# A change to a kernel

A Trainium2 kernel in Tile. Each change is traced through the code before it is run; then its result is given, and at the end why.

## The inputs

From the reference program:

~~~python
D_MODEL = 1024
BATCH = 1
SEQ = 256
DEPTH = 2
PLE_DIM = 256
MIX_WIDTH = 256
N_BRANCH = 4
S5_WIDTH = MIX_WIDTH
S5_GROUP = 16
S5_GROUPS = S5_WIDTH // S5_GROUP
S5_STATE = 64
MLA_HEADS = 4
MLA_NOPE = 64
MLA_ROPE = 32
MLA_V = 64
MLA_Q_LORA = 192
MLA_KV_LORA = 128
Q_BLOCK = 128
HG_HEADS = 4
HG_K = 64
HG_V = 64
HG_CHUNK = 16
RET_HEADS = 4
RET_K = 64
RET_V = 64
RET_CHUNK = 64
D_FF = 3584
N_EXPERTS = 8
TOP_K = 2
D_FF_EXPERT = 3584
MOE_BLOCK = 128
N_DENSE = (DEPTH + 1) // 2
N_MOE = DEPTH // 2
ROPE_BASE = 10000.0
EPS = 1e-5
NEG_INF = -1e30
ALPHA = (2 * DEPTH) ** 0.25
BETA = (8 * DEPTH) ** -0.25
IN_SPLITS = (S5_WIDTH, MLA_Q_LORA, MLA_KV_LORA, MLA_ROPE,
             HG_HEADS * HG_K, HG_HEADS * HG_K, HG_HEADS * HG_V, HG_HEADS * HG_V,
             RET_HEADS * RET_K, RET_HEADS * RET_K, RET_HEADS * RET_V, RET_HEADS * RET_V,
             N_BRANCH * D_MODEL)
D_IN = sum(IN_SPLITS)
kernel_name = 'hybrid_gated_s5_mla_hgrn2_retnet_deepnorm'
~~~

The reference program's inputs, by name, type and shape:

~~~text
x: float32 [1, 256, 1024]
p: float32 [2, 1, 256, 256]
positions: int32 [1, 256]
w_in: float32 [2, 1024, 6752]
s5_a_re: float32 [2, 16, 64]
s5_a_im: float32 [2, 16, 64]
s5_log_dt: float32 [2, 16]
s5_b_re: float32 [2, 16, 64, 16]
s5_b_im: float32 [2, 16, 64, 16]
s5_c_re: float32 [2, 16, 16, 64]
s5_c_im: float32 [2, 16, 16, 64]
s5_d: float32 [2, 256]
s5_w_glu: float32 [2, 256, 256]
mla_q_norm: float32 [2, 192]
mla_kv_norm: float32 [2, 128]
mla_w_uq: float32 [2, 192, 384]
mla_w_ukv: float32 [2, 128, 512]
hg_lb_raw: float32 [2, 256]
hg_norm: float32 [2, 256]
ret_gn_g: float32 [2, 256]
ret_gn_b: float32 [2, 256]
w_branch: float32 [2, 4, 256, 1024]
w_o: float32 [2, 1024, 1024]
ln1_g: float32 [2, 1024]
ln1_b: float32 [2, 1024]
ff_w_gate: float32 [1, 1024, 3584]
ff_w_up: float32 [1, 1024, 3584]
ff_w_down: float32 [1, 3584, 1024]
moe_router: float32 [1, 1024, 8]
moe_w_gate: float32 [1, 8, 1024, 3584]
moe_w_up: float32 [1, 8, 1024, 3584]
moe_w_down: float32 [1, 8, 3584, 1024]
ple_w_gate: float32 [2, 1024, 1024]
ple_w_proj: float32 [2, 256, 1024]
ln2_g: float32 [2, 1024]
ln2_b: float32 [2, 1024]
~~~

## The kernel

This version passes the check below. Parts that the changes do not touch are left out, as marked.

~~~python
import math
from contextlib import ExitStack
import numpy as np
import concourse.bass as bass
import concourse.tile as tile
from concourse import mybir
from concourse._compat import with_exitstack
F32 = mybir.dt.float32
F32R = mybir.dt.float32r
I32 = mybir.dt.int32
U8 = mybir.dt.uint8
U32 = mybir.dt.uint32
# ... lines 13 to 16 left out
P = 128
T = 256
NT = 2
D = 1024
KD = D // P
DEPTH = 2
DIN = 6752
FF = 3584
NE = 8
# ... lines 26 to 29 left out
C_E = 0
# ... lines 31 to 42 left out
def const_blocks():
# ... lines 44 to 48 left out
    lg = np.log(1.0 - 2.0 ** (-5.0 - np.arange(4.0)))
# ... lines 50 to 82 left out
def tile_trunk(ctx, tc, x, p, positions, w_in, s5_a_re, s5_a_im, s5_log_dt, s5_b_re, s5_b_im, s5_c_re, s5_c_im,
# ... lines 84 to 88 left out
    V, G_, S, PE = nc.vector, nc.gpsimd, nc.scalar, nc.tensor
# ... lines 90 to 92 left out
    wp = ctx.enter_context(tc.tile_pool(name="wp", bufs=1))
    act = ctx.enter_context(tc.tile_pool(name="act", bufs=1))
    sm = ctx.enter_context(tc.tile_pool(name="sm", bufs=4))
    drp = ctx.enter_context(tc.tile_pool(name="drp", bufs=1, space=bass.MemoryType.DRAM))
    ph = {}
# ... lines 98 to 101 left out
    V.memset(sm.tile([P, PAD], F32, tag="pad", bufs=1, name="smpad"), 0.0)
# ... lines 103 to 108 left out
    class Stream:
# ... lines 110 to 125 left out
                raw = slot[0].tile([P, src.shape[1], src.shape[2]], F32, tag=slot[1], bufs=slot[2], name="raw")
# ... lines 127 to 137 left out
        def widen(self, slots):
            self.pair = [q for q in self.pair if q[0][0] is wp] + [(q, None) for q in slots]
        def ahead(self, upto=None):
            while self.split < len(self.pieces):
                if self.split in self.marks:
                    self.pair = self.marks.pop(self.split)
                if self.split >= (self.used + len(self.pair) if upto is None else upto):
                    return
                key, b, (r, c), last = self.pieces[self.split]
                src = self.raws[b][0][:, r, c]
                slot = self.pair.pop(0)
                self.pair.append(slot)
                shape = [P, src.shape[1], src.shape[2]]
                n = shape[1] * shape[2]
                if n <= 1024:
                    both = slot[0][0].tile([P, 2] + shape[1:], F32R, tag=slot[0][1], bufs=slot[0][2], name="wparts")
                    hi, lo = both[:, 0], both[:, 1]
                else:
                    hi, lo = (q[0].tile(shape, F32R, tag=q[1], bufs=q[2], name="w" + t) for q, t in zip(slot, ("hi", "lo")))
                S.activation(hi, src, AF.Copy)
                V.tensor_tensor(lo, src, hi.bitcast(F32), op=OP.subtract)
                self.parts[self.split] = (hi, lo)
                self.split += 1
                if last:
                    self.free.append(self.raws.pop(b)[1])
                    self.load()
# ... lines 164 to 169 left out
        def mark(self, key, slots):
            n = next(n for n in range(self.split, len(self.pieces)) if self.pieces[n][0] == key)
            self.marks[n] = slots
    RAW_BUFS, HL_BUFS, MORE_BUFS = 3, 3, 11
    T2, Y_BUFS, DENSE_MORE = 12, 2, 4
    OWN = (wp, "pair", HL_BUFS), None
    ws = Stream()
# ... lines 177 to 179 left out
    side = []
# ... lines 181 to 200 left out
    def mm3(o, ah, al, bh, bl, start, stop):
        PE.matmul(o, ah, bh, start=start, stop=False)
        PE.matmul(o, ah, bl, start=False, stop=False)
        PE.matmul(o, al, bh, start=False, stop=stop)
# ... lines 205 to 210 left out
    def load_x(i):
        t = act.tile([P, NT, D], F32, tag="x", bufs=1, name="xt")
        for tt in range(NT):
            nc.sync.dma_start(t[:, tt, :], (x[0] if i == 0 else x_mid)[tt * P:(tt + 1) * P, :])
        return t
    mix_pool = tc.tile_pool(name="mixc", bufs=1, side="right")
    mixc = mix_pool.__enter__()
# ... lines 218 to 222 left out
    ident = cst[:, C_E:C_E + P]
# ... lines 224 to 271 left out
    def setup(ready, pad):
# ... lines 273 to 275 left out
        PE.transpose(cps[:, 0:P], stg, ident)
# ... lines 277 to 290 left out
        for tt in range(NT):
# ... lines 292 to 310 left out
        S.activation(rcos, angr, AF.Sin, scale=0.5)
        S.activation(stab, thr, AF.Sin)
        S.activation(hh, thr, AF.Sin, scale=0.5)
# ... lines 314 to 327 left out
        V.tensor_scalar(ctab, hh, 1.0, None, op0=OP.add)
# ... lines 329 to 339 left out
        V.tensor_tensor(near, zc, z, op=OP.is_equal)
# ... lines 341 to 343 left out
        V.tensor_scalar(mag, em, 1.0, None, op0=OP.add)
# ... lines 345 to 393 left out
    def s5_setup(i, s5, pad, bank, turn):
# ... lines 395 to 398 left out
        b0, b1, u, v = (bb[:, n] for n in range(4))
        nc.sync.dma_start(b0, dr(s5_b_re, i * 16384, [[16, P], [2048, 8], [1, 16]]))
        nc.sync.dma_start(b1, dr(s5_b_im, i * 16384, [[16, P], [2048, 8], [1, 16]]))
# ... lines 402 to 404 left out
        for o, (x0, x1), op in ((0, (b0, b1), OP.subtract), (1, (b1, b0), OP.add)):
# ... lines 406 to 440 left out
        for n, c1 in enumerate(c1s):
            cp = bank("cp")
            for h in range(2):
                PE.transpose(cp[:, h * P:(h + 1) * P], c1[:, h].rearrange("p g s -> p (g s)"), ident)
            cx = pad[:, 256 * n:256 * n + 256].rearrange("p (g c) -> p g c", g=8)
            S.copy(cx.rearrange("p g c -> p (g c)"), cp[:, 0:256])
# ... lines 447 to 451 left out
        for r in range(2):
            yield from turn()
            for h in range(2):
                tp = bank("vtp")
                for g in range(4):
                    PE.transpose(tp[:, g * P:(g + 1) * P], s5v[r][:, 4 * h + g].rearrange("p r c -> p (r c)"), ident)
                S.copy(vt[r][:, 4 * h:4 * h + 4, :].rearrange("p g s -> p (g s)"), tp)
# ... lines 459 to 476 left out
        S.copy(kr, kp[:, 0:256])
# ... lines 478 to 480 left out
        for b2 in range(2):
            tb = bank("tb")
            for b in range(2):
                bb = 2 * b2 + b
                PE.matmul(tb[:, 256 * b:256 * b + 256], cst[:, C_E + 32 * (3 - bb):C_E + 32 * (3 - bb) + P], kr,
                          start=True, stop=True)
            S.copy(toep[:, :, 2 * b2:2 * b2 + 2, :], tb.rearrange("p (b g c) -> p g b c", b=2, g=8))
        s5.update(q=s5q, vt=vt, toep=toep, dec=dec, c=rtc[:, gs, :], s=rts[:, gs, :], d=d_col(i))
    def split_out(hi, lo, src, scale=None):
        if scale is None:
            S.activation(hi, src, AF.Copy)
            V.tensor_sub(lo, src, hi.bitcast(F32))
        else:
            S.activation(hi, src, AF.Copy, scale=scale)
            V.scalar_tensor_tensor(lo, src, scale, hi.bitcast(F32), op0=OP.mult, op1=OP.subtract)
    def new_parts():
        return [act.tile([P, KD, T], F32R, tag=t, bufs=1, name=t) for t in ("xh", "xl")]
    def turn_half(src, tt, h, hi):
        at = slice(4 * h, 4 * h + 4), slice(tt * P, tt * P + P)
        tp = ax_bank("xtp")
        for k in range(4):
            PE.transpose(tp[:, k * P:(k + 1) * P], src[:, tt, (4 * h + k) * P:(4 * h + k + 1) * P], ident)
# ... lines 503 to 519 left out
    def normalize(src, tt, mv, gb, dst=None, halves=(0, 1)):
# ... lines 521 to 525 left out
    def gain_rows(g_d, b_d, i, slot):
        if slot:
            t = slot[0].tile([P, 2, D], F32, tag=slot[1], bufs=slot[2], name="gb")
            gb = [[t[:, n, 512 * h:512 * h + 512] for h in range(2)] for n in range(2)]
        else:
            t = [ph["more"][0].tile([P, 2, 512], F32, tag="ye", bufs=2, name="gb") for _ in range(2)]
            gb = [[q[:, h, :] for h in range(2)] for q in t]
        for n, src in enumerate((g_d, b_d)):
            for h in range(2):
                nc.sync.dma_start(gb[n][h], dr(src, i * D + 512 * h, [[0, P], [1, 512]]))
        return gb
    def proj_tok(hi, lo, key, n, name, pieces=4, by_tile=False, only=False):
        begun = ph.pop("begun", None)
        banks = begun[0] if begun else [mm_bank(name) for _ in range(NT)]
        def products(q, tt, w):
            tsl = slice(tt * P, tt * P + P)
            for r in range(2):
                kk = 2 * q + r
                mm3(banks[tt][:, :n], hi[:, kk, tsl], lo[:, kk, tsl], w[0][:, r, :], w[1][:, r, :], kk == 0, kk == KD - 1)
        q0 = 0
        if by_tile:
            q0 = 3
            w = begun[1] if begun else [ws.take(*key, q // 2, further=q == 0) for q in range(q0)]
# ... lines 549 to 557 left out
        for q in range(q0, pieces):
            w = ws.take(*key, q // 2)
# ... lines 560 to 564 left out
    def proj_feat(hi, lo, key, nf, name):
        banks = [mm_bank(name) for _ in range(nf // 2)]
        per = 8 // nf
        for q in range(KD // per):
            wh, wl = ws.take(*key, q // 2)
            for r in range(per):
                kk = per * q + r
                for f in range(nf):
                    o = banks[f // 2][:, (f % 2) * T:(f % 2 + 1) * T]
                    fs = slice(f * P, f * P + P)
                    mm3(o, wh[:, r, fs], wl[:, r, fs], hi[:, kk, :], lo[:, kk, :],
                        kk == 0 and f % 2 == 0, kk == KD - 1 and f % 2 == 1)
            if q < KD // per - 1:
# ... lines 578 to 585 left out
    def y_parts(name):
        pool, tag, n = (ph["pool"], "y", ph["y"]) if ph["y"] else (ph["tmp"], "t2", ph["t2"])
        return [pool.tile([P, 2, T], F32R, tag=tag + (q if ph["y"] else ""), bufs=n, name=name + q) for q in "hl"]
    f2 = lambda t: t.rearrange("p (f t) -> p f t", f=2)
    def s5_mixer(i, up, s5, res):
# ... lines 591 to 608 left out
        wr, wi = tmp("wr"), tmp("wi")
        V.tensor_tensor_scan(wr, dec, za, 0.0, op0=OP.mult, op1=OP.add)
        yield 1
        V.tensor_tensor_scan(wi, dec, zc_, 0.0, op0=OP.mult, op1=OP.add)
# ... lines 613 to 615 left out
        wr3, wi3 = g8(wr), g8(wi)
# ... lines 617 to 635 left out
        V.tensor_scalar(y2, y2, 0.044715, 1.0, op0=OP.mult, op1=OP.add)
        V.tensor_mul(y2, y2, ya)
        S.activation(y2, y2, AF.Tanh, scale=math.sqrt(2.0 / math.pi))
        yield 1
        V.scalar_tensor_tensor(ya, y2, 1.0, ya, op0=OP.add, op1=OP.mult)
# ... lines 641 to 658 left out
        S.activation(sg, zps, AF.Tanh, scale=0.5)
# ... lines 660 to 663 left out
        split_out(hi.rearrange("p f t -> p (f t)"), lo.rearrange("p f t -> p (f t)"), sg, 0.5)
        res[0] = (hi, lo)
    def s5_input(ups):
        up = tmp("up", [P, 8, 64])
        for b in range(4):
            for q in range(4):
                dst = up[32 * b:32 * b + 32, q::4, :]
                src = ups[32 * q:32 * q + 32, :].rearrange("p (j a b) -> p j a b", j=2, b=4)[:, :, :, b]
                if (b + q) % 2:
                    S.copy(dst, src)
# ... lines 674 to 676 left out
    def tok_to_y(src, name, scale=None):
        tp = ax_bank(name)
        for f in range(2):
            for tt in range(NT):
                PE.transpose(tp[:, f * T + tt * P:f * T + tt * P + P], src[:, tt, f * P:f * P + P], ident)
        hi, lo = y_parts(name)
        split_out(hi.rearrange("p f t -> p (f t)"), lo.rearrange("p f t -> p (f t)"), tp, scale)
# ... lines 684 to 690 left out
        S.activation(t, ps_ap, AF.Tanh, scale=0.5)
        o = ph["tmp"].tile([P, 256], F32, tag="gate", bufs=4, name=name + "g")
        V.scalar_tensor_tensor(o, t, 1.0, ps_ap, op0=OP.add, op1=OP.mult)
        return o
    def hgrn_in(i, qps, fps):
        own = act.tile([P, 4, 512], F32, tag="pr", bufs=1, name="hg")
# ... lines 697 to 700 left out
        S.activation(th_, qps, AF.Tanh, scale=0.5)
        over = tmp("over")
        V.scalar_tensor_tensor(over, fps, -1.0, xm, op0=OP.mult, op1=OP.subtract)
        V.scalar_tensor_tensor(q, th_, 1.0, qps, op0=OP.add, op1=OP.mult)
        S.activation(e, xm, AF.Exp)
        l1, l2 = tmp("l1"), tmp("l2")
        S.activation(l1, e, AF.Ln, bias=1.0)
        for f in range(2):
            fs = slice(f * T, f * T + T)
# ... lines 710 to 713 left out
        for f in range(2):
            fs = slice(f * T, f * T + T)
# ... lines 716 to 730 left out
    def hgrn_mixer(i, q, k, pm, sm_, late, res):
# ... lines 732 to 734 left out
        idb = ident[:, None, :].to_broadcast([P, 4, P])
# ... lines 736 to 739 left out
        for j in range(8):
# ... lines 741 to 762 left out
            else:
                bk = heads_scores(f2(X), f2(X), (T0,), (T1,), "hgo")
                off = [ph["tmp"].tile([P, 2, P], F32, tag="O%d" % h, bufs=1, name="hgO%d" % h) for h in range(2)]
                for h in range(2):
                    S.copy(off[h].rearrange("p l t -> p (l t)"), bk[h][:, 0:256])
# ... lines 768 to 776 left out
        S.copy(ob, o)
        for tt in range(NT):
# ... lines 779 to 786 left out
        for tt in range(NT):
# ... lines 788 to 805 left out
        V.tensor_tensor(vw(a), src, cos, op=OP.mult)
        V.tensor_tensor(vw(b), src, sin, op=OP.mult)
# ... lines 808 to 811 left out
        for tt in range(NT):
# ... lines 813 to 818 left out
    def ret_mixer(i, rs, late, res):
        yield 2
        rT = ph["tmp"].tile([P, 4, T], F32, tag="t4", bufs=ph["t4"], name="rT")
        for tt in range(NT):
            tp = ax_bank("rtp")
            for c in range(4):
                PE.transpose(tp[:, c * P:(c + 1) * P], rs[tt][:, c * P:(c + 1) * P], ident)
            S.copy(rT[:, :, tt * P:(tt + 1) * P], tp.rearrange("p (c t) -> p c t", c=4))
# ... lines 827 to 847 left out
        V.tensor_reduce(mu, o8, axis=AX.X, op=OP.add)
# ... lines 849 to 854 left out
        for tt in range(NT):
# ... lines 856 to 863 left out
        for tt in range(NT):
# ... lines 865 to 870 left out
    def mla_mixer(i, cn, res):
# ... lines 872 to 879 left out
        for tt in range(NT):
# ... lines 881 to 886 left out
        for tt in range(NT):
# ... lines 888 to 891 left out
        for tt in range(NT):
# ... lines 893 to 896 left out
        for tt in range(NT):
            PE.transpose(ta[:, tt * P:tt * P + P], cn[:, tt, 0:128], ident)
            PE.transpose(ta[:, T + tt * P:T + tt * P + P], cn[:, tt, 192:320], ident)
            PE.transpose(tb[0:64, tt * P:tt * P + P], cn[:, tt, 128:192], ident)
        cT = t3("cT", [P, 3, T])
        S.activation(cT[:, 0, :], ta[:, 0:T], AF.Copy, scale=qg_col(i)[0])
        S.activation(cT[:, 2, :], ta[:, T:2 * T], AF.Copy, scale=kvg_col(i))
        V.tensor_scalar(cT[0:64, 1, :], tb[0:64, 0:T], qg_col(i)[1], None, op0=OP.mult)
# ... lines 905 to 907 left out
        for tt in range(NT):
# ... lines 909 to 913 left out
            S.copy(qs[:, tt, :, 0:64], q4[:, :, 0:64])
# ... lines 915 to 919 left out
        for tt in range(NT):
# ... lines 921 to 923 left out
            S.copy(ks[:, tt, :, 0:64], k4[:, :, 0:64])
            G_.tensor_copy(ks[:, tt, :, 64:96], kpe[:, tt, None, :].to_broadcast([P, 4, 32]))
            S.copy(vs[:, tt, :].rearrange("p (h d) -> p h d", h=4), k4[:, :, 64:128])
        yield 1
        qT = ph["tmp"].tile([P, 4, T], F32, tag="t4", bufs=ph["t4"], name="mqT")
        kT = ph["tmp"].tile([P, 4, T], F32, tag="t4", bufs=ph["t4"], name="mkT")
        for src, dst in ((qs, qT), (ks, kT)):
            for tt in range(NT):
                tp = ax_bank("mtp")
                for h in range(4):
                    PE.transpose(tp[0:96, h * P:(h + 1) * P], src[:, tt, h, :], ident)
                S.copy(dst[0:96, :, tt * P:tt * P + P], tp[0:96, :].rearrange("p (h t) -> p h t", h=4))
# ... lines 936 to 941 left out
        for tt, hs in units:
# ... lines 943 to 948 left out
            mk = mcol(C_ATT + T - n, n)
# ... lines 950 to 957 left out
        for (tt, hs), sc in zip(units, scs):
            wt = tmp("mwt")
            tp = ax_bank("mwp")
            for c in range(4):
                PE.transpose(tp[:, c * P:(c + 1) * P], sc[:, c * P:(c + 1) * P], ident)
            S.copy(wt, tp)
            yield 1
            o = ax_bank("mo")
            for c, h in enumerate(hs):
                for kt in range(tt + 1):
                    PE.matmul(o[:, 64 * c:64 * c + 64], wt[:, (c * (tt + 1) + kt) * P:(c * (tt + 1) + kt + 1) * P],
                              vs[:, kt, 64 * h:64 * h + 64], start=kt == 0, stop=kt == tt)
            m = len(hs)
            S.copy(ob[:, tt * 256 + 64 * hs[0]:tt * 256 + 64 * hs[0] + 64 * m], o[:, 0:64 * m])
        rv = rs.rearrange("p a h -> p (a h)")
        V.reciprocal(rv, rv)
        o8 = ob.rearrange("p (a d) -> p a d", a=8)
        V.tensor_tensor(o8, o8, rv[:, :, None].to_broadcast([P, 8, 64]), op=OP.mult)
        yield 1
# ... lines 977 to 983 stand in the diff
        for e in units:
            for j in range(7):
                for nm, w in (("fg", wg), ("fu", wu)):
                    for h in range(2):
                        add((nm, e, j, h), r_in(w, e, 4 * h, 4, 512 * j, 512), halves(4, 2))
                if last:
                    plan_down(add, wd, r_out, *last)
                last = e, j
        plan_down(add, wd, r_out, *last)
    STEPS = (2, 2, 2, 1)
    def plan_experts(add, units, wg, wu, wd, r_in, r_out, per=1):
        last = None
        of = lambda r: (r,) if per > 1 else ()
        def down():
            e, j = last
            for c in range(4 * j, 4 * j + 2 * STEPS[j]):
                for r in range(per):
                    add(("fd", e, c) + of(r), r_out(wd, e, 2 * c + r, 2 // per), [(ALL, ALL)])
        for e in units:
            for j, n in enumerate(STEPS):
                k = 4 // n
                for nm, w in (("fg", wg), ("fu", wu)):
                    for q in range(KD // k):
# ... lines 1007 to 1009 left out
                if last:
                    down()
                last = e, j
        down()
    def plan_down(add, wd, r_out, e, j):
        for c in range(2):
            add(("fd", e, j, c), r_out(wd, e, 4 * j + 2 * c, 2, 0, D), halves(2, 1))
    def down_rows(t, r0, c, n):
        return dr(t, (r0 + 512 * (c // 4) + c % 4) * D, [[4 * D, P], [D, n], [1, D]])
    def plan(i):
        def win(key, c0, n, per):
            a = 4 if n > 256 else 8
            for b in range(KD // a):
                ws.add((key, i, b), rows(w_in, i * D + a * b * P, a, c0, n, DIN), halves(a, per))
        def gate(n, h):
            win(("g", n, h), 2656 + n * D + 512 * h, 512, 2)
        def branch(n):
            ws.add(("br", n, i), rows(w_branch, (i * 4 + n) * 256, 2, 0, D, D), [(ALL, slice(0, 512)), (ALL, slice(512, D))])
        def ple(c):
            ws.add(("pg", i, c), rows(ple_w_gate, i * D, 8, 256 * c, 256, D), halves(8, 4))
        cols_ = {"ig": (1120, 512, 2), "qf": (608, 512, 2), "u": (0, 256, 4), "c": (256, 352, 2), "qk": (1632, 512, 2),
                 "vg": (2144, 512, 2)}
        for q in SEQ[i]:
# ... lines 1033 to 1038 left out
        for c in range(4):
            ws.add(("wo", i, c), rows(w_o, i * D + 2 * c * P, 2, 0, D, D), halves(2, 1))
        ws.add(("pp", i), rows(ple_w_proj, i * 256, 2, 0, D, D), [(ALL, slice(0, 512)), (ALL, slice(512, D))])
# ... lines 1042 to 1044 left out
        if i % 2 == 0:
            plan_ffn(ws.add, [0], ff_w_gate, ff_w_up, ff_w_down,
                     lambda w, e, r, k, c, n: rows(w, l * D + r * P, k, c, n, FF),
                     lambda w, e, r, k, c, n: rows(w, l * FF + r * P, k, c, n, D))
        else:
            plan_experts(ws.add, range(NE), moe_w_gate, moe_w_up, moe_w_down,
                     lambda w, e, r, k, c, n: rows(w, (l * NE + e) * D + r * P, k, c, n, FF),
                     lambda w, e, c, n: down_rows(w, (l * NE + e) * FF, c, n))
    def mixers(i, xh, xl, s5, ready, end):
        res, hl, rl = {}, {}, {}
# ... lines 1055 to 1058 left out
        def val_gate(key, late, by_tile=False):
            b = proj_tok(xh, xl, key, 512, "pvg", by_tile=by_tile)
            v = tmp("hv", [P, NT, 256])
            g = []
            for tt in range(NT):
                S.copy(v[:, tt, :], b[tt][:, 0:256])
# ... lines 1065 to 1069 left out
        def sec_ig():
            val_gate(("ig", i), hl, True)
        def sec_qf():
            qf = proj_feat(xh, xl, ("qf", i), 4, "pqf")
            while "lb" not in ready:
                step_side(first_)
            gens[2] = start_side(hgrn_mixer(i, *hgrn_in(i, qf[0], qf[1]), hl, res))
            pump()
        def sec_u():
            u = proj_feat(xh, xl, ("u", i), 2, "pu")
            gens[0] = start_side(s5_mixer(i, s5_input(u[0]), s5, res))
            pump()
        def sec_c():
            c = proj_tok(xh, xl, ("c", i), 352, "pc")
            cs = ph["tmp"].tile([P, NT, 352], F32, tag="cs", bufs=1, name="cs")
            for tt in range(NT):
                S.copy(cs[:, tt, :], c[tt][:, 0:352])
            gens[1] = start_side(mla_mixer(i, cs, res))
            pump()
        def sec_qk():
            qk = proj_tok(xh, xl, ("qk", i), 512, "pqk")
# ... lines 1091 to 1096 left out
        def gates(n, h):
            pool, tag = ((ph["pool"], "thg"), (act, "pr"), (act, "x"), (act, "pr"))[ORDER.index(n)]
            if h == 0:
                thg[n] = pool.tile([P, KD, T], F32, tag=tag, bufs=1, name="thg")
            if tag == "x" and first_:
                drain_side(first_, "S5 matrices")
            g = proj_feat(xh, xl, (("g", n, h), i), 4, "pgt")
# ... lines 1104 to 1111 left out
        def branch(n, first=False, last=False):
# ... lines 1113 to 1115 left out
            if last:
                parts.extend(new_parts())
            for h in range(2):
                wh, wl = ws.take("br", n, i)
                for b in range(2):
                    o = mm_bank("pbr")
                    for f in range(2):
                        fs = slice((2 * b + f) * P, (2 * b + f + 1) * P)
                        for kk in range(2):
                            mm3(o[:, f * T:(f + 1) * T], wh[:, kk, fs], wl[:, kk, fs], y[0][:, kk, :], y[1][:, kk, :],
                                kk == 0 and f == 0, kk == 1 and f == 1)
                    tv, av = flat(thg[n], 2 * h + b), flat(thg[ORDER[0]], 2 * h + b)
                    V.scalar_tensor_tensor(tv, tv, 1.0, o, op0=OP.add, op1=OP.mult)
                    if not first:
                        (V if last else G_).tensor_tensor(av, av, tv, op=OP.add)
                    if last:
                        split_out(flat(parts[0], 2 * h + b), flat(parts[1], 2 * h + b), av, 0.5)
# ... lines 1133 to 1136 left out
        for q in SEQ[i]:
# ... lines 1138 to 1141 left out
            elif q != "b3":
                branch(ORDER[int(q[1])], q == "b0")
        drain_side(gens[ORDER[3]], "mixer %d of layer %d" % (ORDER[3], i))
        finished()
        xt = load_x(i)
        branch(ORDER[3], last=True)
        return parts, xt
    def ln_parts(src, add, gb, todo, banks, fill):
# ... lines 1150 to 1153 left out
        def products(tt, h, of=slice(None)):
            hs, tsl = slice(512 * h, 512 * h + 512), slice(tt * P, tt * P + P)
            for (lh, ll), (wh, wl), a, z in todo[of]:
                mm3(banks[tt][h], lh[:, tsl], ll[:, tsl], wh[:, 0, hs], wl[:, 0, hs], a, z)
# ... lines 1158 to 1193 left out
    def out_proj(i, mh, ml, xt, pj):
        gb = ph["gb1"] if i % 2 else gain_rows(ln1_g, ln1_b, i, (ph["pool"], "gain1", 1))
        pt = tmp("pt", [P, NT, 256])
        nc.sync.dma_start(pt, dr(p, i * T * 256, [[256, P], [256 * P, NT], [1, 256]]))
# ... lines 1198 to 1200 left out
        for kk in range(KD):
            w = ws.take("wo", i, kk // 2, further=kk <= KD - late)
            lr = (mh[:, kk, :], ml[:, kk, :]), w, kk == 0, kk == KD - 1
            if kk >= KD - late:
                todo.append(lr)
                continue
            for tt in range(NT):
                tsl = slice(tt * P, tt * P + P)
                for h in range(2):
                    hs = slice(512 * h, 512 * h + 512)
                    mm3(banks[tt][h], mh[:, kk, tsl], ml[:, kk, tsl], w[0][:, 0, hs], w[1][:, 0, hs], kk == 0, False)
            if kk == 1:
                ptp.extend(tok_to_y(pt, "ptt"))
        def add(tt, h, b):
            hs = slice(512 * h, 512 * h + 512)
            V.scalar_tensor_tensor(xt[:, tt, hs], xt[:, tt, hs], ALPHA, b, op0=OP.mult, op1=OP.add)
        def embed(h):
            wh, wl = ws.take("pp", i, further=False)
            for tt in range(NT):
                tsl = slice(tt * P, tt * P + P)
                b = ax_bank("ppp")
                for kk in range(2):
                    mm3(b, ptp[0][:, kk, tsl], ptp[1][:, kk, tsl], wh[:, kk, :], wl[:, kk, :], kk == 0, kk == 1)
                for c in range(2):
                    S.activation(pj[2 * h + c][:, tt, :], b[:, 256 * c:256 * c + 256], AF.Copy, scale=0.5)
# ... lines 1226 to 1228 left out
        def fill1(parts):
            ph["ple"] = mm_bank("ppg"), [ws.take("pg", i, 0, further=False) for q in range(2)]
# ... lines 1231 to 1233 left out
        xh, xl = ln_parts(xt, add, gb, todo, banks, [fill0, fill1, fill2])
        pr = act.tile([P, NT, D], F32, tag="pr", bufs=1, name="pr")
        S.mul(pr, xt, ALPHA)
        return xt, xh, xl, pr
    def ple_products(b, w, xh, xl, tt, ks):
        tsl = slice(tt * P, tt * P + P)
        for kk in ks:
            wh, wl = w[kk // 4]
            mm3(b[:, tt * T:tt * T + T], xh[:, kk, tsl], xl[:, kk, tsl], wh[:, kk % 4, :], wl[:, kk % 4, :],
                kk == 0 and tt == 0, kk == KD - 1 and tt == 1)
    def ple_quarter(i, c, xh, xl, pj, pr):
        begun = ph.pop("ple", None)
        b, w = begun or (mm_bank("ppg"), [ws.take("pg", i, c, further=q == 0) for q in range(2)])
        for tt, ks in ((1, (0, 1, 2, 3)), (1, (4, 5, 6, 7))) if begun else ((0, range(KD)), (1, range(KD))):
            ple_products(b, w, xh, xl, tt, ks)
# ... lines 1249 to 1252 left out
        V.scalar_tensor_tensor(t, t, 1.0, pj[c], op0=OP.add, op1=OP.mult)
        G_.tensor_tensor(pr[:, :, cs], pr[:, :, cs], t, op=OP.add)
    def ffn(units, nt, before, down_end):
        def up_feat(u, j):
            bk = {}
            hi, lo = u["x"]
            for w in ("fg", "fu"):
                bk[w] = [mm_bank("pff") for _ in range(2)]
                for q in range(4):
                    wh, wl = u["take"](w, j, q // 2)
                    for r in range(2):
                        kk = 2 * q + r
                        for f in range(4):
                            fs = slice(f * P, f * P + P)
                            mm3(bk[w][f // 2][:, (f % 2) * T:(f % 2 + 1) * T], wh[:, r, fs], wl[:, r, fs],
                                hi[:, kk, :], lo[:, kk, :], kk == 0 and f % 2 == 0, kk == KD - 1 and f % 2 == 1)
                    pump()
            h2 = hidden()
            for b in range(2):
# ... lines 1272 to 1274 left out
                split_out(*(t[:, 2 * b:2 * b + 2, :].rearrange("p f t -> p (f t)") for t in h2), g)
            return h2, None
        def hidden():
            return [ph["pool"].tile([P, 4, nt * P], F32R, tag="ht" + t, bufs=2, name="ht" + t) for t in "hl"]
        def down(u, j, h2, side_, last):
# ... lines 1280 to 1284 left out
            for c in range(4):
                kk = 4 * j + c
                w = u["take"]("fd", j, c // 2, further=j < 6)
                lh, ll = (t[:, c, :] for t in h2)
                if c >= 4 - late:
                    todo.append(((lh, ll), w, kk == 0, kk == 27))
                    continue
                for tt in range(nt):
                    tsl = slice(tt * P, tt * P + P)
                    for h in range(2):
                        hs = slice(512 * h, 512 * h + 512)
                        mm3(u["acc"][tt][h], lh[:, tsl], ll[:, tsl], w[0][:, 0, hs], w[1][:, 0, hs], kk == 0, kk == 27)
# ... lines 1297 to 1310 left out
    def experts(units, before, down_end):
# ... lines 1312 to 1315 left out
        def up(u, j):
# ... lines 1317 to 1322 left out
            for w in ("fg", "fu"):
                bk[w] = [mm_bank("pff") for _ in range(n)]
                for q in range(KD // k):
                    ab = block(u, k, w, j, q)
                    for h in range(n):
                        for r in range(k):
                            kk = k * q + r
                            mm3(bk[w][h], hi[:, kk, :], lo[:, kk, :], *(t[:, 512 * h:512 * h + 512] for t in ab[r]),
                                kk == 0, kk == KD - 1)
# ... lines 1332 to 1335 left out
            def turn():
# ... lines 1337 to 1339 left out
                for h in range(n):
                    tp = ax_bank("ftp")
                    for c in range(4):
                        PE.transpose(tp[:, c * P:(c + 1) * P], g[h][:, c, :], ident)
                    yield 1
                    h2 = [ph["pool"].tile([P, 4, P], F32R, tag="ht" + t, bufs=2, name="ht" + t) for t in "hl"]
                    u.setdefault("h", {})[2 * j + h] = h2
                    split_out(*(t.rearrange("p c t -> p (c t)") for t in h2), tp)
            return start_side(turn())
        def down(u, j, side_):
# ... lines 1350 to 1352 left out
            for c in range(4 * j, 4 * j + 2 * STEPS[j]):
                ab = block(u, 2, "fd", c)
                for h in range(2):
                    hs = slice(512 * h, 512 * h + 512)
                    for r in range(2):
                        kk = 2 * c + r
                        lh, ll = (t[:, kk % 4, :] for t in u["h"][kk // 4])
                        mm3(u["acc"][0][h], lh, ll, *(t[:, hs] for t in ab[r]), kk == 0, kk == 27)
# ... lines 1361 to 1374 left out
    def dense(i, xh, xl, pj, pr, gb, s5):
        for c in range(4):
            ple_quarter(i, c, xh, xl, pj, pr)
        res = []
        def add(tt, h, b):
            hs = slice(512 * h, 512 * h + 512)
            V.tensor_add(pr[:, tt, hs], pr[:, tt, hs], b)
        def end(u, todo):
            ph["spare"] = "end"
            ws.ahead(ws.used + 2)
            res.extend(ln_parts(pr, add, gb, todo, u["acc"], [fill, lambda _: drain_side(s5_), lambda _: None]))
        def turn(when=None):
            while not ph["spare"] or when and when != ph["spare"]:
                yield 1
        pad = act.tile([P, 2048], F32, tag="x", bufs=1, name="pad")
        s5_ = start_side(s5_setup(i + 1, s5, pad, mm_bank, turn))
# ... lines 1391 to 1407 stand in the diff
        pos, rank, sel, gw = (sm.tile([P, NT, NE], F32, tag=t, bufs=1, name=t) for t in ("pos", "rank", "sel", "gw"))
        nums = sm.tile([P, 2, NT], U32, tag="nums", bufs=1, name="nums")
        cnt = sm.tile([P, 1], I32, tag="cnt", bufs=1, name="cnt")
        def route():
            lg = sm.tile([P, NT, NE], F32, tag="lg", bufs=1, name="lg")
            mx = sm.tile([P, NT], F32, tag="rmx", bufs=1, name="rmx")
# ... lines 1414 to 1426 stand in the diff
            G_.memset(ones[:, 0:P], 1.0)
            c1 = tmp("c1", [P, NT, 8, 8])
            c2 = tmp("c2", [P, NT, 8, 8])
            V.tensor_reduce(mx, lg, axis=AX.X, op=OP.max, negate=True)
            for tt in range(NT):
                S.activation(gw[:, tt, :], lg[:, tt, :], AF.Exp, bias=mx[:, tt:tt + 1])
            V.tensor_tensor(c2, lj, le, op=OP.is_equal)
            V.tensor_tensor(c1, lj, le, op=OP.is_gt)
            V.tensor_tensor(c2, c2, low[:, None, :, :].to_broadcast([P, NT, 8, 8]), op=OP.mult)
            V.tensor_add(c1, c1, c2)
            V.tensor_reduce(rank, c1, axis=AX.X, op=OP.add)
            V.tensor_scalar(sel, rank, 1.5, None, op0=OP.is_lt)
# ... lines 1439 to 1441 left out
            V.tensor_tensor(gw, gw, mx[:, :, None].to_broadcast([P, NT, NE]), op=OP.mult)
# ... lines 1443 to 1449 left out
            all_ = sm.tile([P, NE], F32, tag="all", bufs=1, name="all")
# ... lines 1451 to 1455 left out
        def prepare(pcol, scol, wcol, e):
# ... lines 1457 to 1468 left out
            if e.get("turned"):
                e["ohT"] = ohT = ph["pool"].tile([P, T], F32R, tag="ohT", bufs=1, name="ohT")
                for tt in range(NT):
                    PE.transpose(tp[:, tt * P:tt * P + P], oh[:, tt, :], ident)
# ... lines 1473 to 1475 left out
            e["ws"] = sm.tile([P, 1], F32, tag="ws", bufs=2, name="ws")
            S.copy(e["ws"], tp[:, 256:257])
            xg = rows_of(x_rows, idx, e.get("place", 0), "xg")
            if e.get("turned"):
                S.copy(ohT, tp[:, 0:256])
            yield 3 if e.get("first") else 10
            if e.get("first"):
                gh, gl = (ph["more"][0].tile([P, KD, P], F32R, tag="ye", bufs=2, name="g" + t) for t in "hl")
            else:
                both = act.tile([P, 2, KD, P], F32R, tag="xl" if e.get("odd") else "xh", bufs=1, name="ghl")
                gh, gl = both[:, 0], both[:, 1]
            e["x"] = gh, gl
            for k4 in range(2):
                b = ax_bank("gat")
                for k in range(4):
                    ks = slice((4 * k4 + k) * P, (4 * k4 + k + 1) * P)
                    PE.transpose(b[:, k * P:(k + 1) * P], xg[:, ks], ident)
                yield 1
                split_out(*(t[:, 4 * k4:4 * k4 + 4, :].rearrange("p k t -> p (k t)") for t in (gh, gl)), b)
# ... lines 1495 to 1499 left out
        def combine(e, parts):
            yield 1
            for tt in range(NT):
                for h, (yh, yl) in enumerate(parts):
# ... lines 1504 to 1507 left out
                    V.tensor_add(pr[:, tt, hs], pr[:, tt, hs], cb)
                    yield 1
        def rest_end(e):
            parts = []
            for h in range(2):
                both = ph["more"][0].tile([P, 2, 512], F32R, tag="ye", bufs=2, name="ye")
                yh, yl = both[:, 0], both[:, 1]
                split_out(yh, yl, e["acc"][0][h], e["ws"])
                parts.append((yh, yl))
            e["side"] = start_side(combine(e, parts))
        def down_end(e):
            def store():
                y = ph["more"][0].tile([P, D], F32, tag="ye", bufs=2, name="ye")
                for h in range(2):
                    S.activation(y[:, 512 * h:512 * h + 512], e["acc"][0][h], AF.Copy, scale=e["ws"])
# ... lines 1523 to 1525 left out
        def numbers():
# ... lines 1527 to 1530 left out
            va, vb = (sm.tile([P, NT, NE], F32, tag=t, bufs=1, name=t) for t in ("va", "vb"))
            for e in range(NE - 1):
                V.tensor_scalar(va[:, :, e], pos[:, :, e], float(e * P - NONE), None, op0=OP.add)
            V.memset(va[:, :, NE - 1], 0.0)
# ... lines 1535 to 1545 left out
        def collect():
            yield 3
            for k in range(2):
                got = [rows_of(y_rows, nums[:, k, tt:tt + 1], tt, "yg") for tt in range(NT)]
                yield 8
                for tt in range(NT):
                    for h in range(2):
                        hs = slice(512 * h, 512 * h + 512)
                        V.tensor_add(pr[:, tt, hs], pr[:, tt, hs], got[tt][:, hs])
# ... lines 1555 to 1560 left out
        def scale(h):
            ye.append(tmp("yef"))
            S.activation(ye[h], es[-1]["acc"][0][h], AF.Copy, scale=es[-1]["ws"])
        def final(e):
            drain_side(state["c"], "rows of the others")
            for h in range(2):
                hs = slice(512 * h, 512 * h + 512)
                for tt in range(NT):
                    cb = ax_bank("cmb")
                    PE.matmul(cb, e["ohT"][:, tt * P:tt * P + P].bitcast(F32), ye[h], start=True, stop=True)
                    V.tensor_add(pr[:, tt, hs], pr[:, tt, hs], cb)
                    V.bn_stats(st[tt][:, h, :], pr[:, tt, hs])
        es = [dict(n=e, first=e == 0, odd=e % 2, turned=e == NE - 1, place=e % 2, take=lambda w, *k, e=e, **kw: ws.take(w, e, *k, **kw)) for e in range(NE)]
        def prep(e):
            return prepare(lambda tt: pos[:, tt, e:e + 1], lambda tt: sel[:, tt, e:e + 1],
                                      lambda tt: gw[:, tt, e:e + 1], es[e])
        for tt in range(NT):
            nc.gpsimd.dma_start(x_rows[tt * P:(tt + 1) * P, :], xt[:, tt, :])
        V.memset(ph["more"][0].tile([P, PAD], F32, tag="pad", bufs=1, name="morepad"), 0.0)
# ... lines 1580 to 1585 stand in the diff
        step_side(state["p"])
        ple_quarter(i, 0, xh, xl, pj, pr)
        ple_quarter(i, 1, xh, xl, pj, pr)
        ple_quarter(i, 2, xh, xl, pj, pr)
        ple_quarter(i, 3, xh, xl, pj, pr)
        def before(e, j):
            if j == 0:
                drain_side(state["p"], "preparation of %d" % e)
            if j == 1 and e + 1 < NE:
                state["p"] = start_side(prep(e + 1))
            if (e, j) == (1, 0):
                start_side(numbers())
            if (e, j) == (NE - 1, 1):
# ... lines 1599 to 1601 left out
        order.__exit__(None, None, None)
        gb = gains()
        write(pr, st, gb)
        many = nc.values_load(cnt[0:1, 0:1], min_val=0, max_val=T)
        with tc.If(many > P):
            rest = sm.tile([P, 3, NT, NE], F32, tag="rest", bufs=1, name="rest")
# ... lines 1608 to 1610 left out
            with tc.For_i(0, NE, 1) as ei:
                now = sm.tile([P, 3, NT], F32, tag="now", bufs=1, name="now")
                V.tensor_copy(now, rest[:, :, :, 0])
                nxt = sm.tile([P, 3, NT, NE - 1], F32, tag="nxt", bufs=1, name="nxt")
                V.tensor_copy(nxt, rest[:, :, :, 1:NE])
                V.tensor_copy(rest[:, :, :, 0:NE - 1], nxt)
                more = Stream()
# ... lines 1618 to 1623 left out
                plan_experts(more.add, [0], moe_w_gate, moe_w_up, moe_w_down, blk, blk_down, 2)
                more.start()
                e_ = dict(turned=True, per=2, take=lambda w, *k, **kw: more.take(w, 0, *k, **kw))
# ... lines 1627 to 1629 left out
                drain_side(e_["side"])
            for tt in range(NT):
                for h in range(2):
                    V.bn_stats(st[tt][:, h, :], pr[:, tt, 512 * h:512 * h + 512])
            write(pr, st, gb)
    def write(src, st, gb):
        o = act.tile([P, NT, D], F32, tag="xh", bufs=1, name="o")
        mv = [sm.tile([P, 3], F32, tag="mv", name="mv") for _ in range(NT)]
        for tt in range(NT):
# ... lines 1639 to 1645 left out
        for tt, h in ((0, 0), (0, 1), (1, 0), (1, 1)):
# ... lines 1647 to 1654 left out
    ws.start(1, 2)
    ws.start(1)
    small_loads(nc.sync)
    ws.start()
    ready, s5 = set(), {}
    xh, xl = new_parts()
    for tt in range(NT):
        channel_parts(x0, tt, xh, xl)
    for i in range(DEPTH):
        last = i == DEPTH - 1
        pool = tc.tile_pool(name="mix%d" % i, bufs=1, reuse_waits="tile")
        tpool = tc.tile_pool(name="tmp%d" % i, bufs=1, reuse_waits="tile", side="right")
        ph.update(pool=pool.__enter__(), tmp=tpool.__enter__(), t2=T2, t4=3, y=Y_BUFS, branches=0, turns=0)
        ph.pop("left", None)
        order = tc.manual_schedule(engines={mybir.EngineType.SP})
        def end():
            if "left" not in ph:
                ph["left"] = 0
                order.__enter__()
                tpool.__exit__(None, None, None)
                if last:
                    mix_pool.__exit__(None, None, None)
# ... lines 1677 to 1682 stand in the diff
            ph["left"] -= n
        (mh, ml), xt = mixers(i, xh, xl, s5, ready, end)
        assert not side
        order.__exit__(None, None, None)
        if ph["left"]:
            ws.grow([ph["more"]] * ph["left"])
        pool.__exit__(None, None, None)
# ... lines 1690 to 1698 stand in the diff
        dump("x1_%d" % i, xt)
        if i % 2 == 0:
            gb = gain_rows(ln2_g, ln2_b, i, (ph["pool"], "gain1", 1))
            xh, xl = dense(i, xh, xl, pj, pr, gb, s5)
# ... lines 1703 to 1711 stand in the diff
        'moe_router', 'moe_w_gate', 'moe_w_up', 'moe_w_down', 'ple_w_gate', 'ple_w_proj', 'ln2_g', 'ln2_b']
_OUTS = [((1, 256, 1024), 'float32')]
def kernel(**inputs):
    import numpy as _np
    import concourse.bacc as _bacc
    import concourse.tile as _tile
    from concourse import mybir as _mybir
    from concourse.bass_utils import run_bass_kernel_spmd as _run
    nc = _bacc.Bacc("TRN2", target_bir_lowering=False, num_devices=1)
    arrays, args = {}, []
    consts = dict(zip(("cst", "msk"), const_blocks()))
    for name in _INS + ["cst", "msk"]:
# ... lines 1724 to 1734 left out
~~~

## The check

Each version is built for the chip and then run in the instruction-level simulator with its race detector on. The run must end, and the outputs must be finite and agree with the reference within bounds. A version can fail by a data race, a semaphore race, a deadlock, NaN or inf, wrong values, a read of memory that it has not written, or a refusal by the build. The simulator fills memory that was never written with NaN and refuses most reads of bytes that still belong to an earlier tile. Tile gives a tile its slot at its first write; tiles of one tag take their slots in the order in which the code first writes them, while other ready work may be reordered; a deadlock over slots is found when the kernel is built.

## Change 1, to the kernel above

~~~diff
--- before.py
+++ after.py
@@ -977,7 +977,7 @@
         yield from y_turn(1)
         res[1] = tok_to_y(ob.rearrange("p (a c) -> p a c", a=2), "yb")
     ORDER = (2, 1, 3, 0)
-    SEQ = [(q + " g10 g11 b0 g20 g21 b1 g30 g31 b2 b3").split() for q in (
+    SEQ = [(q + " g10 g11 b0 g20 g21 b1 g30 b2 g31 b3").split() for q in (
         "ig g00 qf u c g01 qk vg", "ig qf g00 u c g01 qk vg")]
     def plan_ffn(add, units, wg, wu, wd, r_in, r_out):
         last = None
@@ -1391,17 +1391,17 @@
         def fill(parts):
             step_side(s5_)
             proj_tok(*parts, ("ig", i + 1), 512, "pvg", by_tile=True, only=True)
-        ws.mark(("fd", 0, 5, 1, 1), [OWN] + [(ph["pool_more"], None)] * DENSE_MORE)
+        ws.mark(("fd", 0, 5, 1, 1), [OWN] + [(ph["more"], None)] * DENSE_MORE)
         ws.mark(("ig", i + 1, 0, 0), [OWN] * HL_BUFS)
         ffn([dict(x=(xh, xl), take=lambda w, *k, **kw: ws.take(w, 0, *k, **kw))], NT, lambda n, j: None, end)
         return res
     def router(i):
         l = i // 2
         wr = tmp("wr", [P, KD, NE])
-        wrh, wrl = (ph["pool"].tile([P, KD, NE], F32R, tag="wr" + n, bufs=1, name="wr" + n) for n in "hl")
+        both = ph["pool"].tile([P, KD, 2 * NE], F32R, tag="wrhl", bufs=1, name="wrhl")
         nc.sync.dma_start(wr, dr(moe_router, l * D * NE, [[NE, P], [NE * P, KD], [1, NE]]))
-        split_out(wrh, wrl, wr)
-        return wrh, wrl
+        split_out(both[:, :, 0:NE], both[:, :, NE:], wr)
+        return both
     def moe(i, xt, xh, xl, pj, pr, wr, more, gains, write):
         l = i // 2
         iota = cst[:, C_IOTA:C_IOTA + P]
@@ -1414,13 +1414,17 @@
             low = cst[:, C_LOW:C_LOW + 64].rearrange("p (e j) -> p e j", e=8)
             lp, lq = ax_bank("lp"), ax_bank("lq")
             for kk in range(KD):
-                mm3(lp[0:8, 0:T], wr[0][:, kk, :], wr[1][:, kk, :], xh[:, kk, :], xl[:, kk, :], kk == 0, kk == KD - 1)
+                PE.matmul(lp[0:16, 0:T], wr[:, kk, :], xh[:, kk, :], start=kk == 0, stop=False)
+            for kk in range(KD):
+                PE.matmul(lp[0:8, 0:T], wr[:, kk, 0:NE], xl[:, kk, :], start=False, stop=kk == KD - 1)
             lgt = tmp("lgt")
-            S.copy(lgt[0:8, 0:T], lp[0:8, 0:T])
+            S.copy(lgt[0:16, 0:T], lp[0:16, 0:T])
             yield 1
             for tt in range(NT):
-                PE.transpose(lq[:, 8 * tt:8 * tt + 8], lgt[0:8, tt * P:tt * P + P], ident[0:8, 0:8])
-            V.tensor_copy(lg, lq[:, 0:16].rearrange("p (a e) -> p a e", a=2))
+                PE.transpose(lq[:, 16 * tt:16 * tt + 16], lgt[0:16, tt * P:tt * P + P], ident[0:16, 0:16])
+            lqv = lq[:, 0:32].rearrange("p (a n e) -> p a n e", a=2, n=2)
+            V.tensor_copy(lg, lqv[:, :, 0])
+            V.tensor_add(lg, lg, lqv[:, :, 1])
             lj = lg[:, :, None, :].to_broadcast([P, NT, 8, 8])
             le = lg[:, :, :, None].to_broadcast([P, NT, 8, 8])
             ones = tmp("ones")
@@ -1580,6 +1584,7 @@
         both_ = act.tile([P, NT, D], F32, tag="x", bufs=1, name="rows")
         places = [both_[:, n, :] for n in range(2)]
         ws.mark(("pg", i, 3, 0), [(OWN[0], more)] * HL_BUFS + [(more, more)])
+        ws.ahead()
         state = {"p": start_side(first_rows())}
         order = tc.manual_schedule(engines={mybir.EngineType.PE, mybir.EngineType.DVE, mybir.EngineType.Activation})
         order.__enter__()
@@ -1677,6 +1682,11 @@
                     more_pool = ctx.enter_context(tc.tile_pool(name="more", bufs=1, reuse_waits="tile", side="right"))
                     ph["more"] = more_pool, "more", MORE_BUFS
                     ph["left"] = MORE_BUFS - 5
+                else:
+                    ph["early"] = tc.tile_pool(name="more%d" % i, bufs=1, reuse_waits="tile", side="right")
+                    ph["more"] = ph["early"].__enter__(), "more", DENSE_MORE
+                ws.widen([ph["more"]] * (5 if last else DENSE_MORE))
+                if last:
                     ph["gb1"] = gain_rows(ln1_g, ln1_b, i, None)
             n = min(ph["left"], 2)
             ws.grow([ph["more"]] * n if n else [])
@@ -1690,9 +1700,7 @@
         pool = tc.tile_pool(name="ffn%d" % i, bufs=1, reuse_waits="tile")
         ph.update(pool=pool.__enter__(), t2=4, t4=3, y=0, spare=False)
         ph["tmp"] = ph["pool"]
-        more = ph["more"] if last else (ph["pool"], "more", DENSE_MORE)
-        ph["pool_more"] = more
-        ws.widen([more] * (HL_BUFS + 2 if last else DENSE_MORE))
+        more = ph["more"]
         pj = [ph["pool"].tile([P, NT, 256], F32, tag="ht" + "hl"[c % 2], bufs=2, name="pj") for c in range(4)]
         wr = router(i) if i % 2 else None
         xt, xh, xl, pr = out_proj(i, mh, ml, xt, pj)
@@ -1703,9 +1711,11 @@
             for tt in range(NT):
                 nc.sync.dma_start(x_mid[tt * P:(tt + 1) * P, :], pr[:, tt, :])
         else:
-            moe(i, xt, xh, xl, pj, pr, wr, more, lambda: gain_rows(ln2_g, ln2_b, i, ws.free.pop(0)), write)
+            moe(i, xt, xh, xl, pj, pr, wr, more, lambda: gain_rows(ln2_g, ln2_b, i, more), write)
         dump("x2_%d" % i, pr)
         pool.__exit__(None, None, None)
+        if not last:
+            ph["early"].__exit__(None, None, None)
 _INS = ['x', 'p', 'positions', 'w_in', 's5_a_re', 's5_a_im', 's5_log_dt', 's5_b_re', 's5_b_im', 's5_c_re', 's5_c_im',
         's5_d', 's5_w_glu', 'mla_q_norm', 'mla_kv_norm', 'mla_w_uq', 'mla_w_ukv', 'hg_lb_raw', 'hg_norm',
         'ret_gn_g', 'ret_gn_b', 'w_branch', 'w_o', 'ln1_g', 'ln1_b', 'ff_w_gate', 'ff_w_up', 'ff_w_down',
~~~

### Trace

1. Hunks in order.
 - SEQ: b2 moves between g30 and g31.
 - dense: the mark at ("fd", 0, 5, 1, 1) takes `ph["more"]` in place of `ph["pool_more"]`.
 - router: one `[P, KD, 16]` tile, tag "wrhl", holds both halves.
 - route: a 16-row product in bank lp, a transpose into lq columns 0:32, then a copy and an add.
 - moe: `ws.ahead()` before the ordered section.
 - end(): a right-side pool "more0" for layer 0, and `ws.widen` moved here.
 - ffn setup: `more = ph["more"]`.
 - tail: gains use tag "more", and "early" is closed after the ffn pool.

2. SEQ. Both `for q in SEQ[i]` loops, in plan and in mixers, read the same list, so weights are planned and taken in one order. Does g30 or b2 meet a live thg? Index 1 and index 3 share (act, "pr"). b1 still precedes g30, as before, so the second "pr" tile follows the last read of the first. Index 2 lies in "x", and b2 reads it. `load_x` takes "x" after the loop. b2 touches thg[3], thg[2] and y, none of which g31 writes. The accumulator `thg[ORDER[0]]` is in "thg", a tag of its own. The bodies of the lines around gates and branch are partly left out; the printed ones close this.

3. Router tile. `split_out(both[:, :, 0:NE], both[:, :, NE:], wr)` writes [P,8,8] twice, and together these fill all 16 columns of each kk. The activation writes hi, then `V.tensor_sub(lo, src, hi.bitcast(F32))` reads a view with the same 4-byte elements. Bytes: 8*16*4 = 512, against 2*256 earlier. Nothing grows.

4. Product. At kk = 0, `lp[0:16, 0:T]` gets start=True with a 16-column stationary operand, so rows 0-7 hold hi·xh and rows 8-15 hold lo·xh. kk = 1 to 7 accumulate. The second loop writes `lp[0:8, 0:T]` with start=False. Are the written bits set there? The Trainium skill's PSUM page says that a matmul without first_mm adds where the bit is set, and that the bits belong to a 32-partition quadrant and a column. The first loop set columns 0:256 in quadrant 0, so kk = 0 of the second loop adds. Rows 8-15 get no stop. The same page says that last_mm has no observable effect, so on hardware those rows are readable after the last write. Output is 256 fp32 = 1 KiB, inside one bank.

5. Are the three terms of mm3 all present? mm3 gave hi·xh + hi·xl + lo·xh. Rows 0-7 hold the first two and rows 8-15 the third. `S.copy(lgt[0:16, 0:T], lp[0:16, 0:T])` moves both. Transposes: tt = 0 writes lq columns 0:16, tt = 1 writes 16:32, from [16,128] with a 16x16 identity. The view "p (a n e)" with a=2, n=2, e=8 gives column 16a + 8n + e: n=0 is hi, n=1 is lo. `V.tensor_copy(lg, lqv[:, :, 0])` then `V.tensor_add(lg, lg, lqv[:, :, 1])` give the sum. The add has one PSUM input and one SBUF input, so the rule of one PSUM tensor for VectorE holds. The second transpose clears bits and not data, so columns 0:16 survive.

6. early pool. In layer 0, end() runs `tpool.__exit__` and then enters "more0" on the right, above mixc, which stays open because only `last` closes it. Four slots of [P,2,1024 elements] F32R are 8 KiB each, 32 KiB. The closed tpool held t2 = 12*2 KiB, gate 4 KiB, t4 = 3*4 KiB and cs 2.75 KiB, already 42 KiB, so the new pool fits in what it left. Later the ffn pool lacks the same 32 KiB that it held before, so that sum does not grow. Closing order: the ffn pool is left-side, "early" is the top of the right side, and layer 1's tpool opens only afterwards.

7. Is any "more0" tile read after the close? `ws.mark(("ig", i + 1, 0, 0), [OWN] * HL_BUFS)` sends layer 1's pieces to wp, and all fd pieces are consumed within ffn. `ph["more"]` is set by end() before dense and moe read it, in both layers; the key "pool_more" has no printed reader left.

8. Widen inside end(). It lies under `if "left" not in ph`, so it runs once. `pair` becomes the 3 OWN entries plus 4 or 5 "more". Pieces split from here until a mark swaps `pair` have 1024 elements, so the one-tile path is used and the None half is not touched. In layer 1, left = 11 - 5 = 6 raws plus 5 pair slots = 11, the tag's count. Does the SP order window form a cycle? A raw load waits for a split, which waits for matmuls of an older piece; those need only older loads. `load_x` behind them is not read by b3's matmuls. No cycle.

9. `ws.ahead()` in moe. Let u be the index of pg 1's first piece, as both pieces of pg 0 are taken by fill1. The mark at ("pg", i, 3, 0) is index u+4. Was it already split, so that `next(...)` finds nothing? The last widening take comes in out_proj with the same width 8 as before, and fill1 and embed pass further=False, so split is as it was at this point. ahead() then emits up to u+3 and, at u+4, swaps pair to 4 entries; u+4 >= u+4 returns. Pieces u to u+3 reuse slots of u-8 to u-5, which are not pg 0's. pg 0's slots, still read by ple_quarter(i, 0) in the ordered section, are those of u+6 and u+7 in the width-8 turn. So no instruction before the section waits on one inside it.

10. Gains. `gain_rows(..., more)` makes an 8 KiB tile of tag "more"; all weight pieces of ws are read by then in program order, so one of 11 slots comes free. gb stays live through the If. Does the inner Stream need all 11? Its setup lines are left out. Its plan uses per=2, whose printed fd pieces hold 1024 elements and so fit OWN alone; nothing printed asks for 11 more slots. The local `more = Stream()` in moe does not alter the tuple that the lambda captured outside.

11. Weighing. No step reached a failure. The riskiest new access is the start=False product onto `lp[0:8]`, in the group opened by the start=True product over `lp[0:16, 0:T]`. What remains open is slot use in the left-out inner stream beside the gains tile. The forecast is that the version passes, with a deadlock over "more" slots as the likeliest alternative.

Verdict before the run: it passes the check (chance of passing: 71 in 100).

### Result

The version passed the check. It also gave the right result on a Trainium2 chip.

## Why change 1 passed

A near version deadlocked:

~~~text
DeadlockException: Deadlock detected!
Tile raw_15796 (needed by I-15779, BassTileLoopBlock from kernel.py::1616) is waiting for a slot of tag 'raw' (without tag= or offset=, a tile's tag is its name) of pool 'wp' (bufs=3); only 1 of that tag's slots is held (by gb_15732), but this control-flow block can't start until as many are free as its body uses.
If the tiles on a line above must be live at the same time, raise bufs= for their tag or give some of them another tag.
  line 1740, in kernel: with _tile.TileContext(nc, schedule_with_timeline_sim=True) as tc:
~~~

From that version to this one:

~~~diff
--- before.py
+++ after.py
@@ -1415,5 +1415,5 @@
             lp, lq = ax_bank("lp"), ax_bank("lq")
             for kk in range(KD):
-                PE.matmul(lp[0:16, 0:T], wr[:, kk, :], xh[:, kk, :], start=kk == 0, stop=kk == KD - 1)
+                PE.matmul(lp[0:16, 0:T], wr[:, kk, :], xh[:, kk, :], start=kk == 0, stop=False)
             for kk in range(KD):
                 PE.matmul(lp[0:8, 0:T], wr[:, kk, 0:NE], xl[:, kk, :], start=False, stop=kk == KD - 1)
@@ -1712,5 +1712,5 @@
                 nc.sync.dma_start(x_mid[tt * P:(tt + 1) * P, :], pr[:, tt, :])
         else:
-            moe(i, xt, xh, xl, pj, pr, wr, more, lambda: gain_rows(ln2_g, ln2_b, i, ws.free.pop(0)), write)
+            moe(i, xt, xh, xl, pj, pr, wr, more, lambda: gain_rows(ln2_g, ln2_b, i, more), write)
         dump("x2_%d" % i, pr)
         pool.__exit__(None, None, None)
~~~

The place that could most easily have broken is the gains tile at the end of `moe`. `write(pr, st, gb)` inside `tc.If(many > P)` still reads `gb`, so that tile stays live across the `tc.For_i(0, NE, 1)` block.

In the near version `gain_rows(ln2_g, ln2_b, i, ws.free.pop(0))` drew the tile from `ws.free`. The message shows where it landed: `gb_15732` holds one slot of tag 'raw' in pool 'wp' (bufs=3). It also gives the rule: the control-flow block can't start until as many slots are free as its body uses. The block's `raw_15796` needs that tag, and `gb`, read before the loop, is read again after it, so its slot is not released before the loop and the build found a deadlock. With one of three slots held, two were free and the block still could not start, so its body uses all three; the inner stream's setup lines are left out.

`gain_rows(ln2_g, ln2_b, i, more)` puts the tile in tag "more" of the right-side pool instead, leaving 'raw' free for the loop.

The other difference, `stop=False` on the 16-row products, is not what the message names. The PSUM skill page says `last_mm` has no observable effect on hardware; the second loop ends the group with `stop=kk == KD - 1`.

The trace in hindsight. The forecast was right. Step 10 decided it: it saw that `gb` stays live through the If and that the inner stream's slots matter. But it counted only tag "more" and never named 'raw' of 'wp', the tag that deadlocked in the near version; its "nothing printed asks for 11 more slots" rests on left-out setup lines. Step 6 says "32 KiB that it held before": true for layer 0, where the old tuple was `(ph["pool"], "more", DENSE_MORE)`, 4 slots of 8 KiB. Step 9's "the same width 8 as before" recounts as 3 + 5 in the last layer. The result settles the open doubts over the inner stream beside the gains tile, the SP-ordered window, and `ws.ahead()` before the ordered section.

To carry over. When a change moves a tile that stays live across a loop block, check which pool tag it occupies and whether the loop's body needs that tag's slots, since the block cannot start until they are free.
